# A change to a kernel

A Trainium2 kernel in Tile for eight cores. Each change is traced through the code before it is run; then its result is given, and at the end why.

## The inputs

From the reference program:

~~~python
D_MODEL = 1024
BATCH = 1
SEQ = 2048
DEPTH = 1
CHUNK = 64
N_META = 16
N_MIXERS = 3
POOL_WINDOWS = (2, 4, 8, 16)
N_POOL_GROUPS = len(POOL_WINDOWS)
POOL_GROUP = D_MODEL // N_POOL_GROUPS
N_HEADS = 8
HEAD_DIM = D_MODEL // N_HEADS
KV_LATENT = D_MODEL // 4
IDX_HEADS = 8
IDX_DIM = 64
TOPK_MAX = 256
Q_BLOCK = 128
CONV_WIDTH = 3
D_FF = -(-8 * D_MODEL // (3 * 256)) * 256
B_PROJ = D_MODEL + KV_LATENT + IDX_HEADS * IDX_DIM + IDX_DIM + IDX_HEADS
ALPHA = (2.0 * DEPTH) ** 0.25
BETA = (8.0 * DEPTH) ** -0.25
LN_EPS = 1e-5
kernel_name = "hybrid_pool_dsa_shortconv_deepnorm_trunk"
_drawn_inputs = setup_float32
def setup_float32(seed: int = 0) -> dict:
    key = jax.random.key(0)
    ks = iter(jax.random.split(key, 32))
    n_a, n_b, n_c = _n_of_kind(0), _n_of_kind(1), _n_of_kind(2)
    def nrm(shape, scale):
        return jax.random.normal(next(ks), shape, jnp.float32) * scale
    def near_one(shape):
        return 1.0 + nrm(shape, 0.02)
    d = D_MODEL
    return {
        "x": nrm((BATCH, SEQ, d), 1.0),
        "meta": nrm((N_META, d), 1.0),
        "a_w_in": nrm((n_a, d, d), d ** -0.5),
        "a_w_group": nrm((n_a, N_POOL_GROUPS, POOL_GROUP, POOL_GROUP), POOL_GROUP ** -0.5),
        "a_scale": near_one((n_a, d)),
        "a_w_out": nrm((n_a, d, d), BETA * d ** -0.5),
        "b_w_in": nrm((n_b, d, B_PROJ), d ** -0.5),
        "b_w_uk": nrm((n_b, N_HEADS, HEAD_DIM, KV_LATENT), HEAD_DIM ** -0.5),
        "b_w_uv": nrm((n_b, N_HEADS, KV_LATENT, HEAD_DIM), KV_LATENT ** -0.5),
        "b_w_out": nrm((n_b, d, d), BETA * d ** -0.5),
        "c_w_in": nrm((n_c, d, 3 * d), d ** -0.5),
        "c_conv": nrm((n_c, CONV_WIDTH, d), CONV_WIDTH ** -0.5),
        "c_w_out": nrm((n_c, d, d), BETA * d ** -0.5),
        "ln_mix_g": near_one((DEPTH, d)),
        "ln_mix_b": nrm((DEPTH, d), 0.02),
        "ffn_w_gu": nrm((DEPTH, d, 2 * D_FF), d ** -0.5),
        "ffn_w_down": nrm((DEPTH, D_FF, d), BETA * D_FF ** -0.5),
        "ln_ffn_g": near_one((DEPTH, d)),
        "ln_ffn_b": nrm((DEPTH, d), 0.02),
    }
def setup_float32(seed=0):
    import zlib
    import numpy as np
    out = dict(_drawn_inputs(seed))
    spreads = {}
    factors = {'meta': 8.0, 'a_scale': 6.832, 'ln_mix_b': 2.743, 'ln_ffn_g': 2.882, 'ln_ffn_b': 2.903}
    for name, (base, spread) in spreads.items():
        noise = np.random.default_rng([zlib.crc32(name.encode()), seed]).standard_normal(out[name].shape)
        drawn = base * np.exp(spread * noise) if base else spread * noise
        out[name] = __import__('jax').numpy.asarray(drawn.astype(out[name].dtype))
    for name, factor in factors.items():
        out[name] = (out[name] * factor).astype(out[name].dtype)
    return out
def setup_inputs():
    return {k: jnp.asarray(v).astype(jnp.bfloat16) for k, v in setup_float32(0).items()}
~~~

## The kernel

This version passes the check below.

~~~python
import concourse.bass as bass
from concourse import mybir
from concourse.libnrt import PhysicalAddress, get_fabric, logical_to_physical_core_id
from concourse.masks import make_identity
F32 = mybir.dt.float32
BF16 = mybir.dt.bfloat16
ACT = mybir.ActivationFunctionType
ALU = mybir.AluOpType
ACTE = mybir.EngineType.Activation
DVE = mybir.EngineType.DVE
PE = mybir.EngineType.PE
POOL = mybir.EngineType.Pool
SP = mybir.EngineType.SP
D = 1024
FF = 2816
NJ = FF // 128
TOK = 256
HALO = 16
W = HALO + TOK
ALPHA = 2.0 ** 0.25
EPS = 1e-5 / ALPHA**2
WINDOWS = (2, 4, 8, 16)
GROUP_ORDER = (3, 2, 1, 0)
JBLOCKS = tuple((j, j + 2) for j in range(0, NJ, 2))
SPLIT_J = 8
CH = 32
NCH = TOK // CH
QC = D // 4
ARRIVALS = ((0, 1), (2, 3), (4,), (5,), (6,), (7,))
def input_shard_spec():
    return {}
class Peers:
    def __init__(self, arm):
        self.me = arm.logical % 8
        first = arm.logical - self.me
        self.pa = [
            PhysicalAddress.from_phys(logical_to_physical_core_id(first + r, arm.node_id_4), node_id=arm.node_id_4)
            for r in range(8)
        ]
    def mask(self, src, dst):
        a, b = self.pa[src], self.pa[dst]
        return get_fabric().get_dma_mask(a.rid, int(a.se_id), b.rid, int(b.se_id))
    def send(self, cc, dst, pieces, sem):
        to = self.pa[dst]
        cc.remote_dma_fused(
            [
                bass.RemoteDMATransfer(
                    dma_engine_mask=self.mask(self.me, dst),
                    pieces=[
                        ([bass.Src(i)], [bass.Dst(o, rid=to.rid, pnc=to.pnc, write_sem=sem.sem)]) for i, o in pieces
                    ],
                )
            ]
        )
    def gathered(self, ranks):
        return sum(self.mask(r, 0).bit_count() for r in ranks)
def kernel(tc, ins, outs):
    nc = tc.nc
    out = outs[0][0]
    x, meta = ins["x"][0], ins["meta"]
    w_in, w_grp, w_out = ins["a_w_in"][0], ins["a_w_group"][0], ins["a_w_out"][0]
    w_gu, w_dn = ins["ffn_w_gu"][0], ins["ffn_w_down"][0]
    with (
        tc.sbuf_pool(name="keep", bufs=1) as keep,
        tc.psum_pool(name="psA", bufs=4) as psA,
        tc.psum_pool(name="psD", bufs=4) as psD,
        tc.manual_schedule(engines={PE, ACTE, DVE, SP, POOL}),
    ):
        gu = keep.tile([128, 8, 2, FF], BF16, name="gu")
        recv = [[keep.tile([128, D], BF16, name=f"recv{c}_{b}") for b in range(2)] for c in range(NCH)]
        h1T = keep.tile([128, 8, TOK], BF16, name="h1T")
        ident = keep.tile([128, 128], BF16, name="ident")
        pair = keep.tile([128, CH], F32, name="pair")
        mask = keep.tile([128, 4, 6], F32, name="mask")
        cols = keep.tile([128, 24], F32, name="cols")
        res = keep.tile([128, NCH - 1, QC], BF16, name="res")
        g1q = keep.tile([128, QC], BF16, name="g1q")
        b1q = keep.tile([128, QC], BF16, name="b1q")
        scratch = tc.dram_tile([TOK, D], BF16, name="scratch")
        g2q = keep.tile([128, QC], BF16, name="g2q")
        b2q = keep.tile([128, QC], BF16, name="b2q")
        half_neg = keep.tile([128, 1], F32, name="half_neg")
        eps = keep.tile([128, 1], F32, name="eps")
        n1 = keep.tile([128, 2, D], BF16, name="n1")
        warm = n1[:, 0, 0:128]
        sc, lncol = cols[:, 0:8], cols[:, 8:24]
        nc.vector.memset(warm, 0.0)
        nc.vector.memset(half_neg[:], -0.5)
        nc.vector.memset(eps[:], EPS)
        def warm_up(n):
            for _ in range(n):
                ps = psA.tile([128, 512], F32, name="pa")
                nc.tensor.matmul(ps[:].rearrange("p (r c) -> p r c", r=4), warm, warm.unsqueeze(1).broadcast_to([128, 4, 128]), start=True, stop=True)
        with (
            tc.sbuf_pool(name="stats", bufs=3) as stats,
            tc.collective(replica_groups=[list(range(8))], shared_outs=[r[:] for rs in recv for r in rs], sems=len(ARRIVALS) + 1) as cc,
        ):
            with tc.sbuf_pool(name="mix", bufs=1) as mix:
                xn = mix.tile([128, 2, D], BF16, name="xn")
                hal = mix.tile([128, 128], BF16, name="hal")
                win = mix.tile([128, 8, D], BF16, name="win")
                wg = mix.tile([128, 4, 2, 256], BF16, name="wg")
                wo = mix.tile([128, 8, D], BF16, name="wo")
                xT = mix.tile([128, 8, W], BF16, name="xT")
                vT = mix.tile([128, 8, TOK], BF16, name="vT")
                yT = mix.tile([128, 8, TOK], BF16, name="yT")
                vecs = mix.tile([128, 128], BF16, name="vecs")
                ones = mix.tile([128, 2 * W], BF16, name="ones")
                def load_win(engine, g, k):
                    c = slice(256 * g, 256 * g + 256)
                    engine.dma_start(
                        win[:, k, c], w_in[128 * k.start : 128 * k.stop, c].rearrange("(k p) c -> p k c", p=128)
                    )
                dummy = stats.tile([128, 1], F32, name="dummy")
                nc.scalar.activation(dummy[:], half_neg[:], ACT.Silu)
                for arm in tc.SwitchCoreId([SP]):
                    first = TOK * (arm.logical % 8)
                    own = x[first : first + TOK, :].rearrange("(t p) c -> p t c", t=2)
                    nc.sync.dma_start(xn[:, :, 0:512], own[:, :, 0:512])
                    halo = x[first - HALO : first, :] if first else meta[:, :]
                    nc.sync.dma_start(hal[:], halo.rearrange("t (d c) -> (t d) c", d=8))
                    load_win(nc.sync, GROUP_ORDER[0], slice(0, 4))
                    nc.sync.dma_start(xn[:, :, 512:1024], own[:, :, 512:1024])
                load_win(nc.sync, GROUP_ORDER[0], slice(4, 8))
                make_identity(nc, ident[:])
                nc.gpsimd.memset(vecs[:], 0.0)
                load_win(nc.sync, GROUP_ORDER[1], slice(0, 4))
                load_win(nc.sync, GROUP_ORDER[1], slice(4, 8))
                for g in GROUP_ORDER[2:]:
                    load_win(nc.sync, g, slice(0, 8))
                nc.sync.dma_start(wg[:], w_grp.rearrange("g (k p) e -> p g k e", p=128))
                for i, v in enumerate((ins["a_scale"][0], ins["ln_mix_g"][0], ins["ln_mix_b"][0])):
                    nc.gpsimd.dma_start(vecs[8 * i : 8 * i + 8, :], v.rearrange("(k p) -> k p", p=128))
                for k in (4, 0):
                    for h in range(2):
                        c = slice(512 * h, 512 * h + 512)
                        nc.sync.dma_start(
                            wo[:, k : k + 4, c],
                            w_out[128 * k : 128 * k + 512, c].rearrange("(k p) c -> p k c", p=128),
                        )
                for a, b in JBLOCKS:
                    for s in range(2):
                        nc.sync.dma_start(
                            gu[:, :, s, 128 * a : 128 * b],
                            w_gu[:, FF * s + 128 * a : FF * s + 128 * b].rearrange("(k p) c -> p k c", p=128),
                        )
                nc.vector.memset(ones[:], 1.0)
                def x_transposed(ds):
                    for d in ds:
                        ps = psA.tile([128, 512], F32, name="pa")
                        for t in range(2):
                            nc.tensor.matmul(
                                ps[:, 128 * t : 128 * t + 128],
                                xn[:, t, 128 * d : 128 * d + 128],
                                ident[:],
                                start=True,
                                stop=True,
                            )
                        if d % 2:
                            nc.vector.tensor_copy(xT[:, d, HALO:W], ps[:, 0:TOK])
                        else:
                            nc.scalar.copy(xT[:, d, HALO:W], ps[:, 0:TOK])
                warm_up(5)
                x_transposed(range(0, 1))
                ps = psD.tile([128, 512], F32, name="d")
                nc.tensor.matmul(ps[:, 0:128], hal[:], ident[:], start=True, stop=True)
                nc.vector.tensor_copy(xT[:, :, 0:HALO], ps[:, 0:128].rearrange("p (t d) -> p d t", d=8))
                x_transposed(range(1, 4))
                with tc.sbuf_pool(name="pool_tmp", bufs=2) as tmp:
                    def sheet(name, g, bufs=2):
                        flat = tmp.tile([128, 2 * W], F32, name=name, bufs=bufs)
                        flat = flat[:, 0 : 2 * (WINDOWS[g] + TOK)]
                        return flat, flat.rearrange("p (c t) -> p c t", c=2)
                    def project(g):
                        w = WINDOWS[g]
                        flat, u = sheet("u", g, 4)
                        first = g == GROUP_ORDER[0]
                        ups = [(psD if first else psA).tile([128, 512], F32, name="d" if first else "pa") for c in range(2)]
                        for lo, hi in ((0, 4), (4, 8)) if g in GROUP_ORDER[:2] else ((0, 8),):
                            for c, ps in enumerate(ups):
                                m = 2 * g + c
                                for k in range(lo, hi):
                                    nc.tensor.matmul(
                                        ps[:, 0 : w + TOK],
                                        win[:, k, 128 * m : 128 * m + 128],
                                        xT[:, k, HALO - w : W],
                                        start=k == 0,
                                        stop=k == 7,
                                    )
                                if hi == 8:
                                    nc.scalar.copy(u[:, c, :], ps[:, 0 : w + TOK])
                                elif first and c == 0:
                                    x_transposed(range(4, 8))
                        return flat, u
                    def summed(g, fu):
                        w = WINDOWS[g]
                        flat, u = fu
                        fa, a = sheet("a", g)
                        fb, b = sheet("b", g)
                        if w == 4:
                            nc.vector.tensor_tensor(a[:, :, 2 : w + TOK], u[:, :, 2 : w + TOK], u[:, :, 1 : w + TOK - 1], ALU.add)
                            nc.vector.tensor_tensor(b[:, :, w : w + TOK], a[:, :, w : w + TOK], a[:, :, w - 2 : w + TOK - 2], ALU.add)
                        else:
                            nc.vector.tensor_tensor_scan(fa, ones[:, 0 : 2 * (w + TOK)], flat, 0.0, ALU.mult, ALU.add)
                            nc.gpsimd.tensor_tensor(b[:, :, w : w + TOK], a[:, :, w : w + TOK], a[:, :, 0:TOK], ALU.subtract)
                        return b
                    def pooled(g, fu, b):
                        w = WINDOWS[g]
                        nc.vector.scalar_tensor_tensor(
                            vT[:, 2 * g : 2 * g + 2, :],
                            b[:, :, w : w + TOK],
                            1.0 / w,
                            fu[1][:, :, w : w + TOK],
                            ALU.mult,
                            ALU.subtract,
                        )
                    def group(g):
                        for e in range(2):
                            m = 2 * g + e
                            ps = psA.tile([128, 512], F32, name="pa")
                            for k in range(2):
                                nc.tensor.matmul(
                                    ps[:, 0:TOK],
                                    wg[:, g, k, 128 * e : 128 * e + 128],
                                    vT[:, 2 * g + k, :],
                                    start=k == 0,
                                    stop=k == 1,
                                )
                            nc.scalar.mul(yT[:, m, :], ps[:, 0:TOK], sc[:, m : m + 1])
                    korder = [2 * g + c for g in GROUP_ORDER for c in range(2)]
                    st1 = [stats.tile([128, 12], F32, name="st1") for t in range(2)]
                    zs = [[psD.tile([128, 512], F32, name="d") for h in range(2)] for t in range(2)]
                    def mixed(t, h, lo, hi):
                        z = zs[t][h]
                        if lo == 0 and t == 0 and h == 1:
                            nc.tensor.matmul(z[:], ident[:], xn[:, t, 512 * h : 512 * h + 512], start=True, stop=False)
                        for i in range(lo, hi):
                            k = korder[i]
                            nc.tensor.matmul(
                                z[:],
                                yT[:, k, 128 * t : 128 * t + 128],
                                wo[:, k, 512 * h : 512 * h + 512],
                                start=i == 0 and (t, h) != (0, 1),
                                stop=i == 7,
                            )
                    def measured(t, h):
                        z = zs[t][h]
                        if (t, h) != (0, 1):
                            nc.vector.tensor_tensor(z[:], z[:], xn[:, t, 512 * h : 512 * h + 512], ALU.add)
                        nc.vector.bn_stats(st1[t][:, 6 * h : 6 * h + 6], z[:])
                    u3 = project(3)
                    b3 = summed(3, u3)
                    u2 = project(2)
                    b2 = summed(2, u2)
                    pooled(3, u3, b3)
                    u1 = project(1)
                    ps = psA.tile([128, 512], F32, name="pa")
                    nc.tensor.matmul(ps[:, 0:24], vecs[:], ident[:, 0:24], start=True, stop=True)
                    nc.vector.tensor_scalar(sc[:, 0:2], ps[:, 0:2], 0.5 / ALPHA, None, ALU.mult)
                    nc.vector.tensor_scalar(sc[:, 2:8], ps[:, 2:8], 1.0 / ALPHA, None, ALU.mult)
                    nc.vector.tensor_copy(lncol, ps[:, 8:24])
                    b1 = summed(1, u1)
                    pooled(2, u2, b2)
                    pooled(1, u1, b1)
                    u0 = project(0)[1]
                    nc.vector.tensor_tensor(vT[:, 0:2, :], u0[:, :, 1 : TOK + 1], u0[:, :, 2 : TOK + 2], ALU.subtract)
                    group(3)
                    group(2)
                    group(1)
                    mixed(0, 0, 0, 4)
                    group(0)
                    mixed(0, 1, 0, 4)
                    mixed(0, 0, 4, 8)
                    measured(0, 0)
                    mixed(0, 1, 4, 8)
                    measured(0, 1)
                def deviation(t):
                    mv = stats.tile([128, 2], F32, name="mv")
                    nc.vector.bn_aggr(mv[:], st1[t][:])
                    ve = stats.tile([128, 1], F32, name="ve")
                    rstd = stats.tile([128, 1], F32, name="rstd")
                    nc.vector.tensor_scalar(ve[:], mv[:, 1:2], EPS, None, ALU.add)
                    nc.gpsimd.tensor_tensor(rstd[:], ve[:], half_neg[:], ALU.pow)
                    return mv[:, 0:1], rstd
                def normed(t, mu, rstd):
                    nb = stats.tile([128, 1], F32, name="nb")
                    nc.vector.scalar_tensor_tensor(nb[:], mu, -1.0, rstd[:], ALU.mult, ALU.mult)
                    nc.scalar.activation(n1[:, t, 0:512], zs[t][0][:], ACT.Identity, bias=nb[:], scale=rstd[:])
                    nc.vector.tensor_scalar(n1[:, t, 512:1024], zs[t][1][:], mu, rstd[:], ALU.subtract, ALU.mult)
                def half(cols, t):
                    return cols.rearrange("p (c i) -> p i c", c=NCH)[:, 16 * t : 16 * t + 16, :]
                def transposed(t):
                    for engine, ds in ((ACTE, range(0, 4)), (DVE, range(4, 7)), (ACTE, range(7, 8))):
                        ps = psD.tile([128, 512], F32, name="d") if t else psA.tile([128, 512], F32, name="pa")
                        for i, d in enumerate(ds):
                            nc.tensor.matmul(
                                ps[:, 128 * i : 128 * i + 128],
                                n1[:, t, 128 * d : 128 * d + 128],
                                ident[:],
                                start=True,
                                stop=True,
                            )
                        for i, d in enumerate(ds):
                            o = half(h1T[:, d, :], t)
                            src = ps[:, 128 * i : 128 * i + 128].rearrange("p (i c) -> p i c", c=NCH)
                            g, b = lncol[:, d : d + 1], lncol[:, 8 + d : 9 + d]
                            if engine == DVE:
                                nc.vector.tensor_scalar(o, src, g, b, ALU.mult, ALU.add)
                            else:
                                nc.scalar.activation(o, src, ACT.Identity, bias=b, scale=g)
                normed(0, *deviation(0))
                mixed(1, 0, 0, 8)
                mixed(1, 1, 0, 4)
                measured(1, 0)
                transposed(0)
                mixed(1, 1, 4, 8)
                measured(1, 1)
                stats_b = deviation(1)
            with (
                tc.sbuf_pool(name="ffn", bufs=1, reuse_waits="tile") as ffn,
                tc.sbuf_pool(name="ffn2", bufs=3, reuse_waits="tile") as ffn2,
            ):
                aT = ffn.tile([128, NJ, TOK], BF16, name="aT")
                wd = ffn.tile([128, NJ, D], BF16, name="wd")
                for a, b in JBLOCKS:
                    nc.sync.dma_start(
                        wd[:, a:b, :], w_dn[128 * a : 128 * b, :].rearrange("(k p) c -> p k c", p=128)
                    )
                def gate_up(j, t=None):
                    n = TOK if t is None else 128
                    def take(cols):
                        if t is None:
                            return cols
                        return cols.rearrange("p (c i) -> p c i", c=NCH)[:, :, 16 * t : 16 * t + 16]
                    ps = psA.tile([128, 512], F32, name="pa")
                    half_sums = [ps[:, 0:n], ps[:, n : 2 * n]]
                    order = [(s, k) for s in range(2) for k in range(8)]
                    if t is not None and j == 0:
                        half_sums[1] = psD.tile([128, 512], F32, name="d")[:, 0:n]
                        order = [(s, k) for k in (0, 1, 4, 2, 5, 3, 6, 7) for s in range(2)]
                    for s, k in order:
                        nc.tensor.matmul(
                            half_sums[s],
                            gu[:, k, s, 128 * j : 128 * j + 128],
                            take(h1T[:, k, :]),
                            start=k == 0,
                            stop=k == 7,
                        )
                    sg = ffn2.tile([128, TOK], F32, name="sg")
                    gate, up, act = sg[:, 0:n], half_sums[1], take(aT[:, j, :])
                    nc.scalar.activation(gate, ps[:, 0:n], ACT.Silu)
                    if t is not None:
                        gate, up = (a.rearrange("p (c i) -> p c i", c=NCH) for a in (gate, up))
                    nc.vector.scalar_tensor_tensor(act, up, 1.0 / ALPHA, gate, ALU.mult, ALU.mult)
                for j in range(SPLIT_J):
                    if j == 2:
                        normed(1, *stats_b)
                    if j == SPLIT_J - 3:
                        transposed(1)
                    gate_up(j, 0)
                def quartered(*pairs):
                    for quarter, v in pairs:
                        for q in range(4):
                            nc.gpsimd.dma_start(
                                quarter[CH * q : CH * q + CH, :], v[0:1, QC * q : QC * q + QC].broadcast_to([CH, QC])
                            )
                nc.gpsimd.dma_start(scratch.rearrange("(t p) d -> p t d", t=2), n1[:])
                quartered((g1q, ins["ln_mix_g"]), (b1q, ins["ln_mix_b"]))
                for q in range(4):
                    nc.gpsimd.dma_start(
                        res[CH * q : CH * q + CH, :, :],
                        scratch.rearrange("(i c) (q d) -> q i c d", c=NCH, q=4)[q, :, 0 : NCH - 1, :],
                    )
                quartered((g2q, ins["ln_ffn_g"]), (b2q, ins["ln_ffn_b"]))
                for c in range(NCH - 1):
                    hg = ffn2.tile([128, QC], F32, name="hg")
                    nc.gpsimd.tensor_tensor(hg[:], res[:, c, :], g1q[:], ALU.mult)
                    nc.gpsimd.tensor_tensor(res[:, c, :], hg[:], b1q[:], ALU.add)
                for j in range(SPLIT_J):
                    gate_up(j, 1)
                for j in range(SPLIT_J, NJ):
                    gate_up(j)
                nc.vector.memset(mask[:], 0.0)
                for b in range(4):
                    nc.vector.memset(mask[CH * b : CH * b + CH, b, :], 1.0)
                for b in range(1, 4):
                    nc.vector.tensor_tensor(
                        pair[:], pair[:] if b > 1 else ident[:, 0:CH], ident[:, CH * b : CH * b + CH], ALU.add
                    )
                nc.scalar.activation(dummy[:], eps[:], ACT.Sqrt)
                rows = out.rearrange("(r i c) d -> c (r i) d", c=NCH, i=CH)
                zc = [None] * NCH
                def down(c, lo, hi):
                    tok = slice(CH * c, CH * c + CH)
                    if lo == 0:
                        zc[c] = psD.tile([128, 512], F32, name="d")
                    z = zc[c]
                    for k in range(lo, hi):
                        for q in range(4):
                            nc.tensor.matmul(
                                z[CH * q : CH * q + CH, 0:QC],
                                aT[:, k, tok],
                                wd[:, k, QC * q : QC * q + QC],
                                start=k == 0,
                                stop=k == NJ - 1,
                            )
                    if lo == 0 and c == NCH - 1:
                        for i in range(2):
                            for q in range(4):
                                nc.tensor.matmul(
                                    z[CH * q : CH * q + CH, 128 * i : 128 * i + 128],
                                    h1T[:, 2 * q + i, tok],
                                    ident[:],
                                    start=False,
                                    stop=False,
                                )
                sts = [None] * NCH
                def measured2(c):
                    st = stats.tile([128, 1, 6], F32, name="st")
                    sts[c] = stats.tile([128, 4, 6], F32, name="stq")
                    if c < NCH - 1:
                        nc.vector.tensor_tensor(zc[c][:, 0:QC], zc[c][:, 0:QC], res[:, c, :], ALU.add)
                    nc.vector.bn_stats(st[:, 0, :], zc[c][:, 0:QC])
                    nc.vector.tensor_tensor(sts[c][:], mask[:], st[:].broadcast_to([128, 4, 6]), ALU.mult)
                def finish(c):
                    z = zc[c]
                    ps = psA.tile([128, 512], F32, name="pa")
                    for q in range(4):
                        nc.tensor.matmul(
                            ps[CH * q : CH * q + CH, 0:24],
                            pair[:],
                            sts[c][:].rearrange("p b s -> p (b s)"),
                            start=True,
                            stop=True,
                        )
                    mv = stats.tile([128, 2], F32, name="mv2")
                    std = stats.tile([128, 1], F32, name="std")
                    rstd = stats.tile([128, 1], F32, name="rstd2")
                    n2 = ffn2.tile([128, QC], F32, name="n2")
                    nc.vector.bn_aggr(mv[:], ps[:, 0:24])
                    nc.scalar.activation(std[:], mv[:, 1:2], ACT.Sqrt, bias=eps[:])
                    nc.vector.scalar_tensor_tensor(n2[:], z[:, 0:QC], mv[:, 0:1], g2q[:], ALU.subtract, ALU.mult)
                    nc.vector.reciprocal(rstd[:], std[:])
                    mine = ffn2.tile([128, QC], BF16, name="mine")
                    nc.vector.scalar_tensor_tensor(mine[:], n2[:], rstd[:], b2q[:], ALU.mult, ALU.add)
                    for arm in tc.SwitchCoreId([POOL, SP]):
                        p = Peers(arm)
                        last = c == NCH - 1
                        batch = next(b for b, cs in enumerate(ARRIVALS) if c in cs)
                        near_sem, far_sem = cc.sems[batch], cc.sems[batch + last]
                        slot = recv[c][p.me // 4][CH * (p.me % 4) : CH * (p.me % 4) + CH, :]
                        pieces = [(mine[CH * q : CH * q + CH, :], slot[:, QC * q : QC * q + QC]) for q in range(4)]
                        if p.me or not last:
                            p.send(cc, 0, pieces, far_sem if p.me > 3 else near_sem)
                        if p.me == 0 and last:
                            near, far = recv[c][0][CH:128, :], recv[c][1][:]
                            for q in range(4):
                                nc.gpsimd.dma_start(rows[c, 0:CH, QC * q : QC * q + QC], mine[CH * q : CH * q + CH, :])
                            cc.wait_inc(near_sem, p.gathered(range(1, 4)), acquire=[near])
                            nc.sync.dma_start(rows[c, CH:128, :], near)
                            cc.wait_inc(far_sem, p.gathered(range(4, 8)), acquire=[far])
                            nc.sync.dma_start(rows[c, 128:256, :], far)
                        elif p.me == 0 and c == ARRIVALS[batch][-1]:
                            blocks = [(b, h) for b in ARRIVALS[batch] for h in range(2)]
                            cc.wait_inc(
                                near_sem,
                                len(ARRIVALS[batch]) * p.gathered(range(8)),
                                acquire=[recv[b][h][:] for b, h in blocks],
                            )
                            for b, h in blocks:
                                nc.sync.dma_start(rows[b, 128 * h : 128 * h + 128, :], recv[b][h][:])
                down(0, 0, 16)
                down(1, 0, 2)
                down(0, 16, NJ)
                measured2(0)
                for c in range(1, NCH):
                    down(c, 2 if c == 1 else 0, 14 if c == 1 else 12)
                    finish(c - 1)
                    down(c, 14 if c == 1 else 12, NJ)
                    measured2(c)
                finish(NCH - 1)
~~~

## The check

Each version is built for the chip and then run in the instruction-level simulator with its race detector on. The run must end, and the outputs must be finite and agree with the reference within bounds. A version can fail by a data race, a semaphore race, a deadlock, NaN or inf, wrong values, a read of memory that it has not written, or a refusal by the build. The simulator fills memory that was never written with NaN and refuses most reads of bytes that still belong to an earlier tile. Tile gives a tile its slot at its first write; tiles of one tag take their slots in the order in which the code first writes them, while other ready work may be reordered; a deadlock over slots is found when the kernel is built.

## Change 1, to the kernel above

~~~diff
--- before.py
+++ after.py
@@ -131,13 +131,15 @@
                 nc.sync.dma_start(wg[:], w_grp.rearrange("g (k p) e -> p g k e", p=128))
                 for i, v in enumerate((ins["a_scale"][0], ins["ln_mix_g"][0], ins["ln_mix_b"][0])):
                     nc.gpsimd.dma_start(vecs[8 * i : 8 * i + 8, :], v.rearrange("(k p) -> k p", p=128))
-                for k in (4, 0):
-                    for h in range(2):
-                        c = slice(512 * h, 512 * h + 512)
-                        nc.sync.dma_start(
-                            wo[:, k : k + 4, c],
-                            w_out[128 * k : 128 * k + 512, c].rearrange("(k p) c -> p k c", p=128),
-                        )
+                for k, c in (
+                    (slice(4, 8), slice(0, 512)),
+                    (slice(0, 4), slice(0, 512)),
+                    (slice(0, 8), slice(512, 768)),
+                    (slice(0, 8), slice(768, 1024)),
+                ):
+                    nc.sync.dma_start(
+                        wo[:, k, c], w_out[128 * k.start : 128 * k.stop, c].rearrange("(k p) c -> p k c", p=128)
+                    )
                 for a, b in JBLOCKS:
                     for s in range(2):
                         nc.sync.dma_start(
@@ -228,18 +230,19 @@
                                 )
                             nc.scalar.mul(yT[:, m, :], ps[:, 0:TOK], sc[:, m : m + 1])
                     korder = [2 * g + c for g in GROUP_ORDER for c in range(2)]
-                    st1 = [stats.tile([128, 12], F32, name="st1") for t in range(2)]
+                    st1 = [stats.tile([128, 18 - 6 * t], F32, name=f"st1_{t}") for t in range(2)]
                     zs = [[psD.tile([128, 512], F32, name="d") for h in range(2)] for t in range(2)]
-                    def mixed(t, h, lo, hi):
-                        z = zs[t][h]
+                    def mixed(t, h, lo, hi, cols=slice(0, 512)):
+                        z = zs[t][h][:, cols]
+                        at = slice(512 * h + cols.start, 512 * h + cols.stop)
                         if lo == 0 and t == 0 and h == 1:
-                            nc.tensor.matmul(z[:], ident[:], xn[:, t, 512 * h : 512 * h + 512], start=True, stop=False)
+                            nc.tensor.matmul(z, ident[:], xn[:, t, at], start=True, stop=False)
                         for i in range(lo, hi):
                             k = korder[i]
                             nc.tensor.matmul(
-                                z[:],
+                                z,
                                 yT[:, k, 128 * t : 128 * t + 128],
-                                wo[:, k, 512 * h : 512 * h + 512],
+                                wo[:, k, at],
                                 start=i == 0 and (t, h) != (0, 1),
                                 stop=i == 7,
                             )
@@ -247,7 +250,10 @@
                         z = zs[t][h]
                         if (t, h) != (0, 1):
                             nc.vector.tensor_tensor(z[:], z[:], xn[:, t, 512 * h : 512 * h + 512], ALU.add)
-                        nc.vector.bn_stats(st1[t][:, 6 * h : 6 * h + 6], z[:])
+                            nc.vector.bn_stats(st1[t][:, 6 * h : 6 * h + 6], z[:])
+                        else:
+                            for i in range(2):
+                                nc.vector.bn_stats(st1[t][:, 6 + 6 * i : 12 + 6 * i], z[:, 256 * i : 256 * i + 256])
                     u3 = project(3)
                     b3 = summed(3, u3)
                     u2 = project(2)
@@ -269,10 +275,10 @@
                     group(1)
                     mixed(0, 0, 0, 4)
                     group(0)
-                    mixed(0, 1, 0, 4)
                     mixed(0, 0, 4, 8)
                     measured(0, 0)
-                    mixed(0, 1, 4, 8)
+                    mixed(0, 1, 0, 8, slice(0, 256))
+                    mixed(0, 1, 0, 8, slice(256, 512))
                     measured(0, 1)
                 def deviation(t):
                     mv = stats.tile([128, 2], F32, name="mv")
@@ -390,54 +396,65 @@
                 nc.scalar.activation(dummy[:], eps[:], ACT.Sqrt)
                 rows = out.rearrange("(r i c) d -> c (r i) d", c=NCH, i=CH)
                 zc = [None] * NCH
-                def down(c, lo, hi):
+                def down(c, lo, hi, cols=slice(0, QC)):
                     tok = slice(CH * c, CH * c + CH)
-                    if lo == 0:
+                    if lo == 0 and cols.start == 0:
                         zc[c] = psD.tile([128, 512], F32, name="d")
                     z = zc[c]
                     for k in range(lo, hi):
                         for q in range(4):
                             nc.tensor.matmul(
-                                z[CH * q : CH * q + CH, 0:QC],
+                                z[CH * q : CH * q + CH, cols],
                                 aT[:, k, tok],
-                                wd[:, k, QC * q : QC * q + QC],
+                                wd[:, k, QC * q + cols.start : QC * q + cols.stop],
                                 start=k == 0,
                                 stop=k == NJ - 1,
                             )
-                    if lo == 0 and c == NCH - 1:
-                        for i in range(2):
-                            for q in range(4):
-                                nc.tensor.matmul(
-                                    z[CH * q : CH * q + CH, 128 * i : 128 * i + 128],
-                                    h1T[:, 2 * q + i, tok],
-                                    ident[:],
-                                    start=False,
-                                    stop=False,
-                                )
+                def residual(c, i):
+                    for q in range(4):
+                        nc.tensor.matmul(
+                            zc[c][CH * q : CH * q + CH, 128 * i : 128 * i + 128],
+                            h1T[:, 2 * q + i, CH * c : CH * c + CH],
+                            ident[:],
+                            start=False,
+                            stop=False,
+                        )
                 sts = [None] * NCH
                 def measured2(c):
                     st = stats.tile([128, 1, 6], F32, name="st")
                     sts[c] = stats.tile([128, 4, 6], F32, name="stq")
-                    if c < NCH - 1:
-                        nc.vector.tensor_tensor(zc[c][:, 0:QC], zc[c][:, 0:QC], res[:, c, :], ALU.add)
+                    nc.vector.tensor_tensor(zc[c][:, 0:QC], zc[c][:, 0:QC], res[:, c, :], ALU.add)
                     nc.vector.bn_stats(st[:, 0, :], zc[c][:, 0:QC])
                     nc.vector.tensor_tensor(sts[c][:], mask[:], st[:].broadcast_to([128, 4, 6]), ALU.mult)
                 def finish(c):
                     z = zc[c]
                     ps = psA.tile([128, 512], F32, name="pa")
-                    for q in range(4):
-                        nc.tensor.matmul(
-                            ps[CH * q : CH * q + CH, 0:24],
-                            pair[:],
-                            sts[c][:].rearrange("p b s -> p (b s)"),
-                            start=True,
-                            stop=True,
-                        )
+                    n = 24
+                    if c < NCH - 1:
+                        for q in range(4):
+                            nc.tensor.matmul(
+                                ps[CH * q : CH * q + CH, 0:24],
+                                pair[:],
+                                sts[c][:].rearrange("p b s -> p (b s)"),
+                                start=True,
+                                stop=True,
+                            )
+                    else:
+                        n = 48
+                        for b in range(4):
+                            for q in range(4):
+                                nc.tensor.matmul(
+                                    ps[CH * q : CH * q + CH, 12 * b : 12 * b + 12],
+                                    pair[CH * b : CH * b + CH, :],
+                                    last_st[CH * b : CH * b + CH, :],
+                                    start=True,
+                                    stop=True,
+                                )
                     mv = stats.tile([128, 2], F32, name="mv2")
                     std = stats.tile([128, 1], F32, name="std")
                     rstd = stats.tile([128, 1], F32, name="rstd2")
                     n2 = ffn2.tile([128, QC], F32, name="n2")
-                    nc.vector.bn_aggr(mv[:], ps[:, 0:24])
+                    nc.vector.bn_aggr(mv[:], ps[:, 0:n])
                     nc.scalar.activation(std[:], mv[:, 1:2], ACT.Sqrt, bias=eps[:])
                     nc.vector.scalar_tensor_tensor(n2[:], z[:, 0:QC], mv[:, 0:1], g2q[:], ALU.subtract, ALU.mult)
                     nc.vector.reciprocal(rstd[:], std[:])
@@ -469,13 +486,24 @@
                             )
                             for b, h in blocks:
                                 nc.sync.dma_start(rows[b, 128 * h : 128 * h + 128, :], recv[b][h][:])
-                down(0, 0, 16)
-                down(1, 0, 2)
-                down(0, 16, NJ)
+                down(0, 0, 20)
+                down(1, 0, 6)
+                down(0, 20, NJ)
                 measured2(0)
-                for c in range(1, NCH):
-                    down(c, 2 if c == 1 else 0, 14 if c == 1 else 12)
+                for c in range(1, NCH - 1):
+                    lo, mid = 6 if c == 1 else 0, max(12, 18 - c)
+                    down(c, lo, mid)
                     finish(c - 1)
-                    down(c, 14 if c == 1 else 12, NJ)
+                    down(c, mid, NJ)
                     measured2(c)
-                finish(NCH - 1)
+                c = NCH - 1
+                last_st = stats.tile([128, 12], F32, name="last_st")
+                for i in range(2):
+                    cols = slice(128 * i, 128 * i + 128)
+                    down(c, 0, 12, cols)
+                    residual(c, i)
+                    down(c, 12, NJ, cols)
+                    if i == 0:
+                        finish(c - 1)
+                    nc.vector.bn_stats(last_st[:, 6 * i : 6 * i + 6], zc[c][:, cols])
+                finish(c)
~~~

### Trace

1. Hunks in order.
 - `wo` loads: four DMAs with new slices, into the same `wo` tile.
 - `st1`: two tags, `st1_0` [128,18] and `st1_1` [128,12].
 - `mixed`: gains `cols`, addressing part of a `zs` bank.
 - `measured`: (0,1) now runs two `bn_stats` of 256 columns.
 - Call order: `mixed(0, 1, ...)` runs after `measured(0, 0)`, as two column halves.
 - `down`: gains `cols`; the residual moves to `residual(c, i)`.
 - `measured2`: the test on c is dropped.
 - `finish`: a new last-chunk branch with `last_st`, 16 matmuls into one `pa` tile, and n=48.
 - Driver: new split points, and chunk 7 in two halves with tile `last_st` [128,12].

2. `wo` coverage. The slices are k 4..7 × columns 0..511, k 0..3 × columns 0..511, then k 0..7 × 512..767 and 768..1023. Together they cover 8×1024. The destination [128,8,256] and the rearranged source [128,8,256] agree. Every `wo` byte read by `mixed` has a writer.

3. `mixed(0, 1, ...)`. The first call has z columns 0..255 and at = 512..767. The identity matmul has start=True, then i=0..7 run with start=False and stop at i=7. The second call has z columns 256..511 and at = 768..1023, again with an identity start=True. Does that second start damage the first half? It clears the written bits over the whole 2 KiB bank, but not the data. The first half has had its last accumulating matmul by then, so its sums stay.

4. `st1[0]` is 18 wide and filled at 0:6 (512 elements), 6:12 and 12:18 (256 each). `bn_aggr(mv[:], st1[t][:])` reads all 18, all written. Are unequal counts combined correctly? Each group of six carries its statistics for its own elements. The Trainium skill does not say how the aggregate weighs them; the printed lines do not settle it. A count-weighted combination would be right, an equal-weighted one wrong. This remains a minor risk. For t=1, `measured(1,0)` and `measured(1,1)` take the first branch and fill 0:6 and 6:12 of 12.

5. PSUM slots for tag `d`. First writes of `zs` remain in the order (0,0), (0,1), (1,0), (1,1). In `down`, `if lo == 0 and cols.start == 0` creates a tile once for each c. The order is zc[0], zc[1], and so on. zc[7] needs a slot after zc[3], whose last reader is in `finish(3)`, issued during c=4. No slot cycle forms.

6. Split points. c=0: 0..20, then 20..22. c=1: 0..6, then lo=6, mid=max(12,17)=17, then 17..22. c=2: 0..16, then 16..22. c=6: 0..12, then 12..22. Each k occurs once. `measured2` runs for c=0..6 only, so `res[:, c, :]` stays within its seven entries.

7. Chunk 7. For i=0, cols is 0..127: k 0..11 with start at k=0, `residual(7,0)` reading h1T block 2q, then k 12..21 with stop. The model columns are 256q+0..127, matching `wd` columns `QC*q + cols.start`. For i=1 the blocks are 2q+1 and columns 256q+128..255. The i=1 start clears bits of a finished half only, so both sums survive.
 Could `bn_stats` on columns 0..127 collide with PE writing columns 128..255 of the same bank? It is a two-engine pair within one tensor, which Tile serializes by bank. The PE waits for the read, and that read follows `finish(6)`, whose PE matmuls are already issued ahead. No cycle.

8. Names. `last_st` is assigned before `finish(7)`; earlier `finish` calls take the other branch. The loop rebinds the outer `cols`, but `sc` and `lncol` were sliced long before, and the helpers use parameters. Both `last_st` parts are written before use.

9. The last-chunk matmuls in `finish`:
 `ps[CH * q : CH * q + CH, 12 * b : 12 * b + 12]`, `pair[CH * b : CH * b + CH, :]`, `last_st[CH * b : CH * b + CH, :]`.
 Arithmetic first: `pair[p, j]` is 1 where p mod 32 = j, so block b is a 32×32 identity. Output columns 12b..12b+11 receive quarter b's statistics in every quadrant q. All 48 columns are written on all 128 partitions, so `bn_aggr` over `ps[:, 0:n]` reads no unwritten byte. Each later start clears only bits. The values would be right if executed serially.

10. Placement: are these matmuls in different row tiles? The operands start at partition 32b with K=32, so the row group is b; the output starts at partition 32q, so the column group is q. The sequence is (b=0; q=0..3), (b=1; q=0..3), up to b=3.
 All sixteen go to the one `pa` tile, one bank. Matmuls (b=0,q=0) and (b=1,q=0) use row tiles 0 and 32 and write the same bank and the same quadrant 0..31, columns 0..11 and 12..23.
 In the other branch all 128 rows contract together, so only column tiles differ, in disjoint quadrants.

11. Does anything order row tile 0's writes against row tile 1's? The Trainium skill's PSUM page says that different row tiles cannot access one PSUM bank at the same time, that software must synchronize them, and that such writes raise a collision from four fp32 columns up. Here there are twelve. Could Tile supply the wait? Two TensorE instructions get queue order only, and that is not enough across row tiles. The TensorE page says that matmuls in different row groups run concurrently, a few nanoseconds apart, though they complete in program order. Disjoint columns do not help, since the rule is by bank and quadrant. No line between b and b+1 waits on anything; the only instructions between are the other q's of the same b. The suspicion stands.

12. After the hazard: `bn_aggr` takes one PSUM input, and the final `scalar_tensor_tensor` takes `z` from PSUM with `g2q` in SBUF. Both are legal. Sends and semaphores are untouched.

13. Ranking. The likeliest fault is the PSUM bank conflict of step 10, which occurs in the last `finish` on every core without depending on values. The unequal-count aggregation of step 4 is weaker. Whether the simulator models concurrent row tiles is the main uncertainty. The forecast is that the race check stops on the last chunk's statistics matmuls.

Verdict before the run: it fails with a data race (chance of passing: 32 in 100).

### Result

The version failed with a data race.

~~~text
concourse.bass_interp.WorkerRaceCondition: Worker process crashed during simulation: 1 (exit code 1)
Worker 1 raised bass_rust.PsumBankConflict: PSUM bank conflict (core 0): PE WRITE(pa_8983) and the earlier PE WRITE(pa_8983) both use PSUM bank 0, partitions 0-31, and nothing orders them: the earlier instruction is PE instruction #2911 and engine PE is only synchronized with PE instructions through #2910. PSUM collision: two Tensor Engine matmuls from different row tiles (stationary operands at SBUF partitions 0 and 32, tiling mode 32x32) write the same PSUM bank quadrant (partitions 0-31 and 0-31) without ordering. The PE array runs different row tiles of one tiling mode concurrently; on trn [cut]
Prior Instruction I-8984 :  PE Matmult wait:S[DVE_88]>=131 out=[dt.float32@pa_8983_set:[[512, 32], [1, 12]]] in=[dt.float32@last_st_8075_set:[[12, 32], [1, 12]], dt.float32@pair_124_set:[[32, 32], [1, 32]]] start_tensor_calc=True stop_tensor_calc=True tile_size=(32, 32) tile_position=(0, 0)  layer=timed_kernel
Current Instruction I-8988 :  PE Matmult out=[dt.float32@pa_8983_set+12:[[512, 32], [1, 12]]] in=[dt.float32@last_st_8075_set+384:[[12, 32], [1, 12]], dt.float32@pair_124_set+1024:[[32, 32], [1, 32]]] start_tensor_calc=True stop_tensor_calc=True tile_size=(32, 32) tile_position=(32, 0)  layer=timed_kernel
Prior Instruction Traceback:
File "kernel.py", line 509, in kernel
finish(c)
File "kernel.py", line 446, in finish
nc.tensor.matmul(
Current Instruction Traceback:
File "kernel.py", line 509, in kernel
finish(c)
~~~

## Trying a fix

Steps 10 and 11 found this fault. The message's stationary partitions 0 and 32 are b=0 and b=1 at q=0 in `finish(7)`: I-8984 writes columns 0..11, I-8988 columns 12..23 of `pa_8983`, partitions 0-31, with only queue order. The message is cut after "on trn".

~~~diff
--- before.py
+++ after.py
@@ -442,13 +442,12 @@
                     else:
                         n = 48
-                        for b in range(4):
-                            for q in range(4):
-                                nc.tensor.matmul(
-                                    ps[CH * q : CH * q + CH, 12 * b : 12 * b + 12],
-                                    pair[CH * b : CH * b + CH, :],
-                                    last_st[CH * b : CH * b + CH, :],
-                                    start=True,
-                                    stop=True,
-                                )
+                        for q in range(4):
+                            nc.tensor.matmul(
+                                ps[CH * q : CH * q + CH, 0:48],
+                                pair[:],
+                                last_sts[:].rearrange("p b s -> p (b s)"),
+                                start=True,
+                                stop=True,
+                            )
                     mv = stats.tile([128, 2], F32, name="mv2")
                     std = stats.tile([128, 1], F32, name="std")
@@ -499,4 +498,5 @@
                 c = NCH - 1
                 last_st = stats.tile([128, 12], F32, name="last_st")
+                last_sts = ffn.tile([128, 4, 12], F32, name="last_sts")
                 for i in range(2):
                     cols = slice(128 * i, 128 * i + 128)
@@ -507,3 +507,9 @@
                         finish(c - 1)
                     nc.vector.bn_stats(last_st[:, 6 * i : 6 * i + 6], zc[c][:, cols])
+                    nc.vector.tensor_tensor(
+                        last_sts[:, :, 6 * i : 6 * i + 6],
+                        mask[:],
+                        last_st[:, 6 * i : 6 * i + 6].unsqueeze(1).broadcast_to([128, 4, 6]),
+                        ALU.mult,
+                    )
                 finish(c)
~~~

Four matmuls now contract all 128 rows, so no two row tiles share the bank; their outputs lie in four separate quadrants. The mask keeps quarter b in columns 12b..12b+11, and both halves fill all 48 columns. `last_sts` adds 192 bytes per partition in `ffn`, where room remains, and nothing beside `mix`. The unequal counts of step 4 and any later fault remain the smaller risks; a pass is likely. Chance of passing: 88 in 100.

The patched version passed the check.

The run confirms that the conflict is gone and that the masked statistics pass; the patched version was not run on a chip. The patch cures the fault: each of four matmuls contracts all 128 rows and writes its own quadrant. It gives up the 32-row matmuls of the last `finish` and adds two VectorE multiplications, but keeps the column halves of chunk 7. The code shows no other place to mend.

## Why change 1 failed

The rule that decides the case is the one in the message and in the Trainium skill's PSUM page: different row tiles may not write one bank quadrant at once, and software must order them. Before the change, `pair[:]` and the whole of `sts[c]` protected these lines: one contraction over all 128 rows left column tiles alone to differ, in disjoint quadrants.

The fault is to be expected on a chip too: for such writes that page records error 1004 from four fp32 columns per matmul, and here there are twelve.

The trace in hindsight. Steps 10 and 11 decided the case, and both hold. Step 12 misnames one line: the `scalar_tensor_tensor` that reads `z` and `g2q` is the first of the two in `finish`, and the final one reads `n2`, `rstd` and `b2q`, all in SBUF; its conclusion that both are legal stands. The doubt in step 13, whether the simulator models concurrent row tiles, is settled: it does. Step 4 left open how `bn_aggr` weighs groups of 512, 256 and 256 elements. The patched version leaves those lines alone and passes, so the check accepts them; a chip was not run.

To carry over. Where matmuls run in different row tiles of one tiling mode, as when a full 128-row matmul is split into smaller-K matmuls by operand start partition, check whether those row tiles write one PSUM bank quadrant, even at disjoint columns, with nothing more than queue order between them; TensorE queue order does not separate them.
